# A change to a kernel

A Trainium2 kernel in raw Bass. Each change is traced through the code before it is run; then its result is given, and at the end why.

## The inputs

From the reference program:

~~~python
D_MODEL = 2048
BATCH = 1
SEQ = 256
DEPTH = 1
PLE_DIM = 256
ATTN_HEADS = 16
ATTN_KV_HEADS = 4
ATTN_HEAD_DIM = 64
ATTN_GROUP = ATTN_HEADS // ATTN_KV_HEADS
ATTN_Q_WIDTH = ATTN_HEADS * ATTN_HEAD_DIM
ATTN_KV_WIDTH = ATTN_KV_HEADS * ATTN_HEAD_DIM
WINDOW = 128
ATTN_BLOCK = 128
ROPE_THETA = 10000.0
HGRN_WIDTH = D_MODEL // 2
HGRN_EXPAND = 128
HGRN_HEADS = HGRN_WIDTH // HGRN_EXPAND
HGRN_DK = HGRN_EXPAND
HGRN_DV = HGRN_WIDTH // HGRN_HEADS
HGRN_CHUNK = 64
D_FF = ((8 * D_MODEL + 3 * 256 - 1) // (3 * 256)) * 256
RMS_EPS = 1e-6
IN_SIZES = (ATTN_Q_WIDTH, ATTN_KV_WIDTH, ATTN_KV_WIDTH,
            HGRN_HEADS * HGRN_DK, HGRN_HEADS * HGRN_DK, HGRN_HEADS * HGRN_DV, HGRN_HEADS * HGRN_DV,
            D_MODEL, D_MODEL)
IN_WIDTH = sum(IN_SIZES)
HEAD_DIM = 128
N_HEADS_A = 8
N_HEADS_B = 8
MIX_WIDTH = (N_HEADS_A + N_HEADS_B) * HEAD_DIM
KV_RANK = 256
IDX_HEADS = 16
IDX_DIM = 64
TOPK_MAX = 256
N_BUCKETS = 32
MAX_DISTANCE = 128
D_FF_2 = 5632
EPS = 1e-6
def setup_inputs(seed=0):
    out = dict(first_inputs(seed))
    for name, value in second_inputs(seed + 1).items():
        if name != "x":
            out[name + "_2"] = value
    return out
def setup_inputs(seed=0):
    import zlib
    import numpy as np
    out = dict(_drawn_inputs(seed))
    spreads = {}
    factors = {'hgrn_gnorm': 3.204,
     'g_mix_post': 3.331,
     'g_ffn_pre': 3.302,
     'g_ffn_post': 4.448,
     'g_ple_pre': 8.0,
     'g_ple_post': 4.571,
     'kv_norm_g_2': 8.0,
     'fgate_b_2': 64.0,
     'norm1_g_2': 5.098,
     'norm2_g_2': 8.0,
     'conv_b_2': 7.944,
     'final_g_2': 7.93}
    for name, (base, spread) in spreads.items():
        noise = np.random.default_rng([zlib.crc32(name.encode()), seed]).standard_normal(out[name].shape)
        drawn = base * np.exp(spread * noise) if base else spread * noise
        out[name] = __import__('jax').numpy.asarray(drawn.astype(out[name].dtype))
    for name, factor in factors.items():
        out[name] = (out[name] * factor).astype(out[name].dtype)
    return out
~~~

## The kernel

This version passes the check below. Parts that the changes do not touch are left out, as marked.

~~~python
from contextlib import ExitStack
import numpy as np
import concourse.bass as bass
from concourse import mybir
F32 = mybir.dt.float32
F32R = mybir.dt.float32r
U8 = mybir.dt.uint8
I32 = mybir.dt.int32
ALU = mybir.AluOpType
ACT = mybir.ActivationFunctionType
AX = mybir.AxisListType
P = 128
T = 256
D = 2048
NC = D // P
DFF = 5632
NF = DFF // P
UT = 8
UW = UT * P
RAW = 4
BT = 4
BW = BT * P
SPL = 6
LOOK = 5
# ... lines 25 to 32 stand in the diff
CUT = -2e38
TOPK = 64
LEVELS = [64, 32, 16, 8, 4, 2, 1]
AQ, AK, AV, HQ, HF, HI, HG, GA, GB = 0, 1024, 1280, 1536, 2560, 3584, 4608, 5632, 7680
BQ0, BKV, BIQ, BIK, BIW, FQ, FK, FV, FB = 0, 1024, 1280, 2304, 2368, 2384, 3408, 4432, 5456
# ... lines 38 to 43 left out
PCOL, NPRM = columns([
    ("g_mix_pre", 16), ("g_mix_post", 16), ("g_ffn_pre", 16), ("g_ffn_post", 16), ("g_ple_pre", 16),
# ... lines 46 to 65 left out
def block2_columns():
# ... lines 67 to 69 left out
    for name, base, n in (("aq", BQ0, 8), ("kv", BKV, 2), ("iq", BIQ, 8), ("bq", FQ, 8), ("bk", FK, 8), ("bv", FV, 8)):
        for i in range(n):
            out[name, i] = nat(base, i)
    m = [-1] * P
    m[0:64] = range(BIK, BIK + 64)
    m[64:80] = range(BIW, BIW + 16)
    m[96:104] = range(FB, FB + 8)
# ... lines 77 to 86 stand in the diff
        for name in ("hf", "hq", "hi"):
            keys += [(name, 4 * half + i) for i in range(4)]
    keys += [("ga", i) for i in range(16)]
    for key in keys:
        mix1 += [("w_in", key, c) for c in range(NC)]
    for f, part in ((0, range(8)), (1, range(8, NC))):
        for n in part:
            mix1 += [("w_attn_branch", n, c) for c in range(8)]
        for h in range(4 * f, 4 * f + 4):
            mix1 += [("w_in", ("hg", h), c) for c in range(NC)]
    for n in range(NC + 1):
        if n < NC:
# ... lines 99 to 109 stand in the diff
                out += [(up, NF + made, c) for c in range(NC)]
# ... lines 111 to 127 stand in the diff
        for i in range(8):
            mix2 += [("w_in_2", (name, i), c) for c in range(NC)]
            if name == "bq":
                mix2 += [("w_uk_2", i, c) for c in range(2)]
            if name == "bv":
                mix2 += [("w_uv_2", i, c) for c in range(2)]
    for half in range(2):
        for n in range(NC):
            mix2 += [("w_o_2", n, 8 * half + c) for c in range(8)]
    return [("ws_mix1", mix1), ("ws_ffn1", ffn("w_gate_up", "w_down")), ("ws_ple", ple),
            ("ws_mix2", mix2), ("ws_ffn2", ffn("w_up_2", "w_down_2"))]
def units_of(n):
    return (n + UT - 1) // UT
class Queue:
    def __init__(self, sem):
        self.sem, self.items, self.count, self.seen = sem, [], 0, {}
    def waits(self, waits):
        need = {}
        def walk(w):
            if w is None:
# ... lines 148 to 158 left out
    def __call__(self, fn, *waits, mark=True):
        need = self.waits(waits)
        if mark:
            self.count += 1
        self.items.append((need, fn, (self.sem, 1) if mark else None))
        return (self.sem, self.count) if mark else None
    def dma(self, fn, sem, *waits):
        self.items.append((self.waits(waits), fn, (sem, 16)))
    def emit(self, eng):
        for need, fn, inc in self.items:
            for s, v in need:
                eng.wait_ge(s, v)
            ins = fn(eng)
            if inc:
                ins.then_inc(inc[0], inc[1])
class Slot:
    def __init__(self, ap):
        self.ap, self.free, self.held = ap, [], False
class Ring:
    def __init__(self, aps):
        self.slots, self.n = [Slot(a) for a in aps], 0
    def next(self):
        self.n += 1
        return self.slots[(self.n - 1) % len(self.slots)]
    def has(self, n=1):
        return sum(not s.held for s in self.slots) >= n
    def take(self):
        for _ in self.slots:
            s = self.next()
            if not s.held:
                s.held = True
                return s
        raise AssertionError("no buffer left")
    def give(self, s, free):
        s.held, s.free = False, free
class Later:
    r = None
def program(nc, d, out):
    ctx = ExitStack()
    with ctx:
# ... lines 199 to 202 left out
        pe, act, dve, pool, sp = (Queue(sem(n)) for n in ("s_pe", "s_act", "s_dve", "s_pool", "s_sp"))
# ... lines 204 to 206 left out
        X = sb("X", [P, NC, T])
        XS = sb("XS", [P, NC, 2 * T], F32R)
# ... lines 209 to 220 left out
        banks = [ctx.enter_context(nc.psum_tensor(f"bank{i}", [P, 512], F32)) for i in range(8)]
        W = Ring([b[:, :] for b in banks[0:3]])
        S = [Slot(b[:, :]) for b in banks[3:8]]
# ... lines 224 to 239 left out
        def load(queue, name, dst, src, *waits):
            s = sem(name)
            queue.dma(lambda e: e.dma_start(dst, src), s, *waits)
            return (s, 16)
        def tt(o, a, b, op):
            return lambda e: e.tensor_tensor(o, a, b, op)
# ... lines 246 to 253 left out
        def acp(o, a):
            return lambda e: e.copy(o, a)
        def fn_(o, a, f, scale=1.0, bias=None, accum=None):
            def go(e):
                kw = {}
                if bias is not None:
                    kw["bias"] = bias
                if accum is not None:
# ... lines 262 to 264 left out
        def mm(o, l, r, start, stop):
            return lambda e: e.matmul(o, l, r, start=start, stop=stop, skip_group_check=True)
# ... lines 267 to 276 left out
        lo_tok, pe_done = {}, {}
        state = {"fetch": 0, "split": 0, "tile": 0, "batch": -1, "late": 0}
        sides, tasks = [], []
        def fetch_unit(u):
# ... lines 281 to 284 left out
            sp.dma(lambda e: e.dma_start(raw[:, r, :], src), raw_sem[r],
                   lo_tok[(u - RAW + 1) * (UT // BT) - 1] if u >= RAW else None)
        def split_batch(b):
# ... lines 288 to 293 left out
            free = pe_done[b - SPL] if b >= SPL else None
            t = act(acp(hi[:, s, :], src), (raw_sem[u % RAW], 16 * (u // RAW + 1)), free)
            lo_tok[b] = dve(tt(lo[:, s, :], src, hi[:, s, :].bitcast(F32), ALU.subtract), t, free)
        def step(whole=True):
            state["late"] = 0
            for g in (list(tasks) if whole else []):
                if next(g, "end") == "end":
                    tasks.remove(g)
            for g in list(sides):
                if next(g, "end") == "end":
                    sides.remove(g)
        def settle(cond):
            n = 0
            while not cond():
                step()
                n += 1
                assert n < 500, "nothing moves"
        def finish():
            settle(lambda: not tasks and not sides)
        def finish_tasks():
            settle(lambda: not tasks)
        def next_tile():
            b, pos = tile_batch[state["tile"]]
            state["tile"] += 1
            if b != state["batch"]:
                state["batch"] = b
                while state["split"] <= min(b + LOOK, nbatch - 1):
                    split_batch(state["split"])
                step(b % (UT // BT) == 0)
# ... lines 323 to 345 stand in the diff
            for _ in range(n):
                yield
        def evict_to(bank, tok, o, free=None, r=None, scale=None):
            while not TMP.has():
                yield
            s = TMP.take()
            t = act(acp(s.ap, bank.ap[:, T:2 * T]), tok, s.free)
# ... lines 353 to 356 left out
            if r is not None:
                while r.r is None or state["late"] >= 2:
                    yield
                state["late"] += 1
                if scale is None:
# ... lines 362 to 365 left out
        def evict_u(bank, tok, r=None):
# ... lines 367 to 371 left out
        def split_to(dst, src, g, tok, free):
            h, l = dst[:, 0:T], dst[:, T:2 * T]
            if g is None:
                t = act(acp(h, src), tok, free)
# ... lines 376 to 380 left out
        def now(gen):
            while True:
                try:
                    next(gen)
                except StopIteration as e:
                    return e.value
        def split_bank(dst, src, bank, tok, free):
            h = dst[..., 0:T]
            t = act(acp(h, src), tok, free)
# ... lines 390 to 393 left out
        class Squares:
            def __init__(self, n=NC):
                self.slot, self.tok, self.left, self.end = ACC.next(), None, n, None
            def add(self, src, tok):
                s = SQ.next()
                self.left -= 1
                t = act(fn_(s.ap, src, ACT.Square), tok, s.free)
                if self.tok is None:
                    self.tok = pool(cp(self.slot.ap, s.ap), t, self.slot.free)
                elif self.left:
# ... lines 404 to 409 left out
        def rms(squares, n, bank):
            r = RT.next()
            p = bank.ap[:, 0:T]
            s, t = squares.end
            pe(mm(p, ones, squares.slot.ap, True, False), squares.tok, bank.free, mark=False)
            t = pe(mm(p, ones, s.ap, False, True), t)
# ... lines 416 to 426 left out
        def roots_next():
            act(fn_(small[:, 95:96], const("eps"), ACT.Sqrt))
        def rms_later(squares, n, bank, holder):
            def go():
# ... lines 431 to 437 stand in the diff
                bank.held = False
            return go()
        def table(tok_list, tensor, base=0):
            def rhs(i):
                settle(lambda: tok_list[i] is not None)
                return tensor[:, base + i, :], tok_list[i]
            return rhs
        def hold(queues, tok):
            for q in queues:
                q.items.append((q.waits([tok]), lambda e: e.nop(), None))
        t_prm = load(sp, "s_prm", prm[:, :], d["prm"])
        t_xs = []
        for q in range(4):
            t_xs.append(load(sp, f"s_x{q}", X[:, 4 * q:4 * q + 4, :], d["x"][:, 4 * q:4 * q + 4, :]))
            if q < 3:
                fetch_unit(q)
        t_cst = load(sp, "s_cst", cst[:, :], d["cst"])
# ... lines 455 to 459 left out
        xs_tok = []
        x_free = []
        for c in range(NC):
            xs_tok.append(now(split_to(XS[:, c, :], X[:, c, :], col("g_mix_pre", c), t_xs[c // 4], None)))
# ... lines 464 to 466 left out
        def squares_side():
            for c in range(NC):
                t = sq.add(X[:, c, :], t_xs[c // 4])
                yield
            x_free.extend([xs_tok[-1], t])
        sides.append(squares_side())
        xrhs = table(xs_tok, XS)
# ... lines 474 to 482 left out
        a_ka = [region(o_ + 2048 + 256 * i, 256) for i in range(2)]
# ... lines 484 to 493 left out
        t_lf = load(sp, "s_lvl", lvl_f, d["lvl"].rearrange("p n t -> p (n t)"))
        posi = a_pos.bitcast(I32)
        t_pos = load(sp, "s_pos", posi, d["positions"].to_broadcast([P, T]))
# ... lines 497 to 499 left out
        TWO_PI = 2.0 * np.pi
# ... lines 501 to 518 left out
        def rotation_side():
            yield from pause(6)
# ... lines 521 to 527 left out
            t_lvl.append(dve(cp(lvl[:, :, :].rearrange("p n t -> p (n t)"), lvl_f), t_lf))
        sides.append(rotation_side())
# ... lines 530 to 533 left out
        def bounds_side():
            yield from pause(18)
# ... lines 536 to 547 left out
        sides.append(bounds_side())
        z = nc.dram_tensor("t5rows", [8, P, 512], F32, kind="Internal").ap()
        oh = a_oh[0:32, :]
        t5s = a_t5[0:8, :]
        t_oh = load(sp, "s_oh", oh, d["onehot"])
        t5c = prm[0:32, PCOL["t5"][0]:PCOL["t5"][1]]
# ... lines 554 to 563 stand in the diff
        def ev_rope(key, outs, i):
            def go(bank, tok):
                t = yield from evict_to(bank, tok, outs[i], None, pre)
                kv[key, i] = t
                if i == 0:
                    return
                a, b = outs
                while "t" not in rot:
                    yield
                while not U.has(4):
                    yield
                m = [U.take() for _ in range(4)]
                t1 = pool(tt(m[0].ap, b, a_sin, ALU.mult), t, kv[key, 0], m[0].free, rot["t"])
                t2 = pool(tt(m[1].ap, a, a_sin, ALU.mult), m[1].free)
                t3 = dve(tt(m[2].ap, a, a_cos, ALU.mult), t, m[2].free, rot["t"])
                t4 = dve(tt(m[3].ap, b, a_cos, ALU.mult), m[3].free)
                yield
                yield
                for j in range(4):
                    src, base = slice(32 * j, 32 * j + 32), 64 * (j % 2)
                    t5_ = dve(tt(outs[j // 2][base:base + 32, :], m[2].ap[src, :], m[0].ap[src, :], ALU.subtract),
                              t1, t2, t3, t4)
                    t6 = dve(tt(outs[j // 2][base + 32:base + 64, :], m[3].ap[src, :], m[1].ap[src, :], ALU.add),
                             t1, t2, t3, t4)
                    if j == 1:
                        yield
                for x in m:
                    U.give(x, [t6])
                kv[key] = [t5_, t6]
# ... lines 593 to 599 stand in the diff
            for k in range(2):
                t2 = pe(tr(b.ap[:, k * P:(k + 1) * P], u.ap[:, k * P:(k + 1) * P], ident), t, b.free)
            U.give(u, [t2])
            yield
            yield
            t3 = act(acp(dst, b.ap[:, 0:2 * P].rearrange("p (k n) -> p k n", k=2)), t2, free)
            b.free, b.held = [t3], False
            done(t3)
        def ev_turned(dst, r, free, done):
            def go(bank, tok):
                u, t = yield from evict_u(bank, tok, r)
                yield
                yield from turned(u, t, dst, S[4], free, done)
            return go
        def softmax(s_ap, H, tok, sc_, sink=None):
            st, nm, sm, es = (sc_[:, 2 * H * i:2 * H * i + 2 * H] for i in range(4))
            t1 = dve(lambda e: e.tensor_reduce(st[:, 0:H], s_ap[:, :, 0:P], AX.X, ALU.max), tok)
            t2 = dve(lambda e: e.tensor_reduce(st[:, H:2 * H], s_ap[:, :, P:3 * P], AX.X, ALU.max), tok)
            if sink is not None:
# ... lines 619 to 622 left out
            if sink is not None:
                t4 = dve(tt(v(es), v(nm), sk, ALU.add), t3)
            yield from pause(GAP[H - 1][0])
# ... lines 626 to 630 left out
            if sink is not None:
                t5 = act(fn_(es, es, ACT.Exp), t4)
            yield from pause(GAP[H - 1][1])
            if sink is not None:
# ... lines 635 to 640 left out
            yield from pause(GAP[H - 1][2])
            return t7
        def turn_probs(s_ap, pt_ap, bks, tok, free):
            for h, b in enumerate(bks):
                for i, c in enumerate((0, P, 2 * P)):
# ... lines 646 to 648 left out
            for h, b in enumerate(bks):
                t2 = act(acp(pt_ap[:, h, :], b.ap[:, 0:3 * P]), t, free)
                b.free = [t2]
            yield from pause(GAP[len(bks) - 1][3])
# ... lines 653 to 656 left out
        def attention_side(w):
            sa, pa, bks = a_s[w], a_pt[w], S[2 * w:2 * w + 2]
            pt_free, s_free = [], []
            for x in range(w, 8, 2):
                gp, j = x // 4, x % 4
                rows = slice(64 * (j % 2), 64 * (j % 2) + 64)
                while not all(k in kv for k in (("q", 2 * gp), ("q", 2 * gp + 1), "k", ("v", 0), ("v", 1))):
                    yield
                yield from pause(8 if x == 1 else 1)
                for i, b in enumerate(bks):
                    g = 2 * gp + i
                    for (q0, kn, o) in ((0, P, 0), (P, 2 * P, P)):
                        t = pe(mm(b.ap[:, o:o + kn], a_qa[g][j // 2][rows, q0:q0 + P], a_ka[j // 2][rows, 0:kn],
                                  True, True), kv["q", g], kv["k"], b.free)
                yield from pause(3)
# ... lines 672 to 735 left out
        def hgrn_side(f):
# ... lines 737 to 764 left out
            toks = [htok[h, x] for h in heads for x in ("q", "k", "v")]
# ... lines 766 to 815 left out
            def places(n):
# ... lines 817 to 824 left out
                before = at[n - 1].get("c")
# ... lines 826 to 849 left out
            for k in range(2):
                b = S[k]
                for i2 in range(2):
# ... lines 853 to 855 left out
                    pe(mm(o[:, 0:P], v0, st4[:, 2 * i, :], True, True), t4, b.free, toks, mark=False)
                    pe(mm(o[:, P:T], v0, st01[:, i, :], True, False), mark=False)
                    t = pe(mm(o[:, P:T], v1, st4[:, 2 * i + 1, :], False, True))
                sqs.append([t, b])
# ... lines 860 to 863 left out
            for k, (tk, b) in enumerate(sqs):
                oq = A["q"][:, 512 * k:512 * k + 512]
                sqb = A["b"][:, 512 * k:512 * k + 512]
                t5_ = act(acp(oq, b.ap), tk, qk_free)
# ... lines 868 to 871 left out
            for k, (t5_, sqb, oq) in enumerate(sqs):
                b = S[2 + k]
                sqs[k] = (pe(mm(b.ap, ones, sqb, True, True), t5_, b.free), sqb, oq)
            yield
            yield
            for k, (tk, sqb, oq) in enumerate(sqs):
                b = S[2 + k]
# ... lines 879 to 883 left out
            for k, (tk, sqb, oq) in enumerate(sqs):
# ... lines 885 to 913 left out
        def ev_ga(n):
            def go(bank, tok):
                t = yield from evict_to(bank, tok, X[:, n, :], x_free, pre)
                yield
                ga_tok[n] = act(fn_(X[:, n, :], X[:, n, :], ACT.Sigmoid), t)
# ... lines 919 to 928 stand in the diff
            for i in range(2):
                group(xrhs, NC, ev_rope(("q", g), a_qa[g], i))
        for f in range(2):
            for ev in (ev_hf, ev_hq, ev_hi):
                for i in range(4):
                    group(xrhs, NC, ev(4 * f + i))
            sides.append(hgrn_side(f))
        for n in range(NC):
            group(xrhs, NC, ev_ga(n))
# ... lines 938 to 944 left out
        def ev_wa(n):
            def go(bank, tok):
                u, t = yield from evict_u(bank, tok)
                ga_tok[n] = t = dve(tt(X[:, n, :], X[:, n, :], u.ap, ALU.mult), t, ga_tok[n])
# ... lines 949 to 951 left out
        mx_tok = [None] * NC
        def ev_wb(n):
            def go(bank, tok):
# ... lines 955 to 960 left out
                m_tok[n] = dve(tt(X[:, n, :], X[:, n, :], u.ap, ALU.add), t, ga_tok[n])
                U.give(u, [m_tok[n]])
            return go
        def merged_side(free):
            for c in range(0, NC, 3):
                part = [n for n in range(c, min(c + 3, NC))]
                while any(m_tok[n] is None for n in part):
                    yield
                both = [split_to(XS[:, n, :], X[:, n, :], None, m_tok[n], free) for n in part]
                for g in both:
                    next(g)
                yield
                for n, g in zip(part, both):
                    mx_tok[n] = now(g)
        for f, part in ((0, range(8)), (1, range(8, NC))):
            for n in part:
                group(table(ya_tok, HS), 8, ev_wa(n))
            for h in range(4 * f, 4 * f + 4):
                group(xrhs, NC, ev_hg(h))
        for n in range(NC + 1):
            if n < NC:
                last_gb = group(xrhs, NC, ev_gb(n))
            if n == NC - 1:
                sides.append(merged_side(last_gb))
            if n:
                last_wb = group(table(yh_tok, HS, 8), 8, ev_wb(n - 1))
# ... lines 987 to 989 left out
        arena1 = [att_done, hdone[0], hdone[1], yh_tok[7]]
        t_p = load(pool, "s_p", pbuf, d["p"], arena1)
        def p_split(slot, free):
            return [now(split_to(HS[:, slot + i, :], pbuf[:, i, :], None, t_p, free)) for i in range(2)]
        def proj(n, slot, bank):
            for k in range(2):
                o = bank.ap[:, T * k:T * k + T]
                for c in range(2):
                    wh, wl, u, ends = next_tile()
                    h, l = HS[:, slot + c, 0:T], HS[:, slot + c, T:2 * T]
                    pe(mm(o, wh, h, c == 0, False), lo_tok[u], p_tok, bank.free, mark=False)
                    pe(mm(o, wh, l, False, False), mark=False)
                    t = pe(mm(o, wl, h, False, c == 1))
                    if ends:
                        pe_done[u] = t
            def evict():
                yield from pause(3 + n % 8 // 2)
                er_tok[n] = er_tok[n + 1] = act(
                    acp(ER[:, n:n + 2, :].rearrange("p c t -> p (c t)"), bank.ap), t, arena1)
                bank.free = [er_tok[n]]
            bank.free = None
            tasks.append(evict())
        Y = region(0, NC * T).rearrange("p (c t) -> p c t", c=NC)
        y_tok = [None] * NC
        def ev_post(n, gname, squares, free):
            def go(bank, tok):
                t = yield from evict_to(bank, tok, Y[:, n, :], free)
                t2 = squares.add(Y[:, n, :], t)
                yield
                y_tok[n] = dve(ts(Y[:, n, :], Y[:, n, :], col(gname, n), None, ALU.mult), t2)
            return go
        def add_post(squares, gnext, xs_free, x_tok, filler):
            finish_tasks()
            filler(0)
            r = now(rms(squares, D, S[4]))
            nxt = Squares()
            toks, part = [None] * NC, {}
            def produce():
                for c in range(NC + 2):
                    if c < NC:
                        t = dve(tt(Y[:, c, :], Y[:, c, :], r.ap, ALU.mult), r.tok, y_tok[c])
                        t = pool(tt(X[:, c, :], X[:, c, :], Y[:, c, :], ALU.add), t, x_tok)
                        part[c] = act(fn_(XS[:, c, 0:T], X[:, c, :], ACT.Identity, scale=col(gnext, c)), t, xs_free)
                    if c > 1:
                        h, l = XS[:, c - 2, 0:T], XS[:, c - 2, T:2 * T]
                        toks[c - 2] = dve(stt(l, X[:, c - 2, :], col(gnext, c - 2), h.bitcast(F32),
# ... lines 1036 to 1038 left out
                y_tok[:] = [toks[-1]] * NC
            def squares_later():
                while toks[-1] is None:
                    yield
                for c in range(NC):
                    nxt.add(X[:, c, :], toks[c])
                    yield
            g = produce()
            for n in range(AHEAD):
# ... lines 1048 to 1051 left out
                next(g)
            sides.extend([g, squares_later()])
            return nxt, toks
        def no_filler(i):
            pass
# ... lines 1057 to 1067 stand in the diff
        nxt, xs_tok = add_post(post, "g_ffn_pre", last, t_x, filler1)
        def ffn(nxt, xs_tok, pre, mid, down, hs_free):
            rhs = table(xs_tok, XS)
            hs_tok = [None] * 16
            last_up = [None]
            def pair(i, free):
                slot = i % 16
                eg, eu = mid(i, slot, free, hs_tok)
                hs_tok[slot] = None
# ... lines 1077 to 1084 stand in the diff
            for pi, (a, b) in enumerate(PARTS):
                while made < min(b + 1, NF):
                    pair(made, hs_free)
                    made += 1
                def rhs_h(i, a=a):
                    slot = (a + i) % 16
                    settle(lambda: hs_tok[slot] is not None)
                    return HS[:, slot, :], hs_tok[slot]
                n = 0
# ... lines 1094 to 1101 stand in the diff
        def gated(u, t, keep):
            while not U.has():
                yield
            s = U.take()
# ... lines 1106 to 1121 left out
        def mid1(i, slot, free, hs_tok):
# ... lines 1123 to 1127 left out
            def up(bank, tok):
                v, t = yield from evict_u(bank, tok, pre1)
                yield from times_gate(v, t, keep, slot, free, hs_tok)
            return gate, up
        post1 = Squares()
        def down1(n, pi):
            def go(bank, tok):
                if pi == 0:
# ... lines 1136 to 1140 left out
                if pi == 2:
# ... lines 1142 to 1146 left out
        last_up, hs_free = ffn(nxt, xs_tok, pre1, mid1, down1, last_wb)
        def filler2(i):
            if i == 0:
                p_tok[:] = p_split2
            proj(8 + 2 * i, 12, S[i])
        p_split2 = p_split(12, hs_free)
        pre2 = Later()
        nxt, xs_tok = add_post(post1, "g_ple_pre", last_up, None, filler2)
        post2 = Squares()
        def ev_ple(n, free):
            def go(bank, tok):
                u, t = yield from evict_u(bank, tok, pre2)
                yield
                t = act(fn_(u.ap, u.ap, ACT.Sigmoid), t)
                yield
                while er_tok[n] is None:
                    yield
                t = dve(tt(Y[:, n, :], u.ap, ER[:, n, :], ALU.mult), t, er_tok[n], free)
                U.give(u, [t])
                t = post2.add(Y[:, n, :], t)
                yield
# ... lines 1168 to 1176 stand in the diff
        b_iq = region(0, 2048).rearrange("p (c t) -> p c t", c=8)
        b_bk = b_iq
        b_bq = region(2048, 2048).rearrange("p (c t) -> p c t", c=8)
        b_bv = region(4096, 2048).rearrange("p (t n) -> p t n", t=2)
        b_ql = region(6144, 4096).rearrange("p (c t) -> p c t", c=16)
# ... lines 1182 to 1199 left out
        ar_free = [xs_tok, y_tok]
        rhs = table(xs_tok, XS)
        mt, plain = {}, {}
        def ev_misc(bank, tok):
            t = yield from evict_to(bank, tok, b_misc, ar_free, pre3)
            ta = dve(cp(b_ki[0:64, :], b_misc[0:64, :]), t, ar_free)
# ... lines 1206 to 1216 left out
            yield from pause(2)
            t1 = act(fn_(aa, aa, ACT.Exp), t1)
            yield from pause(2)
            t1 = dve(ts(aa, aa, 1.0, None, ALU.add), t1)
            yield from pause(2)
            t1 = act(fn_(aa, aa, ACT.Ln), t1)
            yield from pause(2)
            t = dve(tt(zz, zz, aa, ALU.subtract), t, t1)
            t = dve(lambda e: e.tensor_tensor_scan(b_misc[rows, :], const("ones", 0, T, rows), zz, 0.0,
                                                   ALU.mult, ALU.subtract), t)
            U.give(u, [t])
            U.give(v, [t])
# ... lines 1229 to 1235 stand in the diff
            yield
            for k in range(2):
                t2 = pe(tr(b.ap[:, k * P:(k + 1) * P], b_misc[:, k * P:(k + 1) * P], ident), t, b.free)
            yield
            yield
            for k in range(2):
                dve(ts(b_wi[:, 16 * k:16 * k + 16], b.ap[:, k * P + 64:k * P + 80], 0.03125, None, ALU.mult), t2)
                t3 = dve(ts(b_cum8[k], b.ap[:, k * P + 96:k * P + 104], -1.0, None, ALU.mult), ar_free)
            b.free, b.held = [t3], False
            mt["wi"] = t3
        def ev_plain(key, o, free, scale=None, r=pre3):
            def go(bank, tok):
                plain[key] = yield from evict_to(bank, tok, o, free, r, scale)
            return go
        def ev_wait(key, o, wait, free, scale=None):
            def go(bank, tok):
                while wait not in mt:
                    yield
                plain[key] = yield from evict_to(bank, tok, o, mt[wait], pre3, scale)
            return go
        kvs = Squares(2)
        def ev_kv(i):
            def go(bank, tok):
                t = yield from evict_to(bank, tok, b_c[:, i, :], ar_free, pre3)
                kvs.add(b_c[:, i, :], t)
                plain["kv", i] = t
                if i == 0:
# ... lines 1263 to 1269 stand in the diff
                for k in range(2):
                    t2 = dve(stt(b_c[:, k, :], b_c[:, k, :], col("kvg", k), r.ap, ALU.mult, ALU.mult),
                             r.tok, plain["kv", k], kvs.end[1])
                mt["c"] = t2
# ... lines 1274 to 1281 left out
                t4 = act(acp(b_ct, b.ap.rearrange("p (q r) -> p q r", q=2)), t3, ar_free)
                b.free, b.held = [t4], False
# ... lines 1284 to 1286 left out
        def ev_aq(i):
            def go(bank, tok):
                u, t = yield from evict_u(bank, tok, pre3)
                yield
                aq_tok[i] = yield from split_to(HS[:, 8 + i, :], u.ap, None, t, last)
                U.give(u, [aq_tok[i]])
            return go
        def index_side():
            while not all(k in mt for k in ("ki", "wi")):
                yield
            t_acc = [ar_free, ar_free]
            relu_free = [ar_free, ar_free]
            at = {}
            for x in range(18):
# ... lines 1301 to 1314 left out
                if 0 <= h < 16:
                    b = S[h % 4]
# ... lines 1317 to 1319 left out
                if h < 16:
                    c, rows = h // 2, slice(64 * (h % 2), 64 * (h % 2) + 64)
                    while ("iq", c) not in plain:
                        yield
                    b = S[h % 4]
                    for (q0, kn, o) in ((0, P, 0), (P, 2 * P, P)):
                        at[h] = pe(mm(b.ap[:, o:o + kn], b_iq[rows, c, q0:q0 + P], b_ki[rows, 0:kn], True, True),
                                   plain["iq", c], mt["ki"], b.free)
                    mt["iq_pe"] = at[h]
                yield from pause(IXA)
            mt["iq_read"] = [mt["iq_pe"]]
            t = dve(tt(b_w[0], b_sc, const("causal"), ALU.add), t_acc, ar_free)
            prev = [t, t]
            for n in range(TOPK // 8):
                a, o = b_w[n % 2], b_w[(n + 1) % 2]
                tm = []
                for i in range(2):
                    part = slice(P * i, P * i + P * (i + 1))
                    m8 = b_max[:, 8 * i:8 * i + 8]
                    tm.append(dve(lambda e, m8=m8, a=a, part=part: e.max(m8, a[:, part]), prev[i], ar_free))
                for i in range(2):
                    part = slice(P * i, P * i + P * (i + 1))
                    m8 = b_max[:, 8 * i:8 * i + 8]
                    prev[i] = dve(lambda e, m8=m8, a=a, o=o, part=part: e.match_replace(
                        o[:, part], m8, a[:, part], TAKEN), tm[i], ar_free)
                yield from pause(IXB)
# ... lines 1346 to 1348 left out
        def bias_load(h, free):
            s = sem(f"s_bias{h}")
            dst = b_bias[h % 2]
            for i in range(2):
                src = bass.AP(tensor=z.tensor, offset=h * P * 512 + 255 - P * i, ap=[[511, P], [1, P * (i + 1)]])
                o = dst[:, P * i:P * i + P * (i + 1)]
                pool.dma(lambda e, o=o, src=src: e.dma_start(o, src), s, t5["z"], free)
            return (s, 32)
        def dsa_side(w):
            while not all(k in mt for k in ("sel", "c", "ct")):
                yield
            sc_ = small[:, 40 + 16 * w:56 + 16 * w]
# ... lines 1361 to 1366 stand in the diff
                for (q0, kn, o) in ((0, P, 0), (P, 2 * P, P)):
                    for k in range(2):
                        t = pe(mm(b.ap[:, o:o + kn], b_ql[:, 2 * h + k, q0:q0 + P], b_c[:, k, 0:kn],
                                  k == 0, k == 1), plain["ql", h, 0], plain["ql", h, 1], mt["c"], b.free)
# ... lines 1371 to 1381 left out
                b2 = S[2 * w + 1]
                for k in range(2):
                    o = b2.ap[:, T * k:T * k + T]
                    c0, c1_ = (b_ct[:, q, k * P:(k + 1) * P] for q in range(2))
                    pe(mm(o[:, 0:P], c0, pa[:, 0, 0:P], True, True), t, mt["ct"], b2.free, mark=False)
                    pe(mm(o[:, P:T], c0, pa[:, 0, P:2 * P], True, False), mark=False)
                    t2 = pe(mm(o[:, P:T], c1_, pa[:, 0, 2 * P:3 * P], False, True))
# ... lines 1389 to 1404 left out
        def fox_side(w):
            sa, pa, b = f_s[w], f_pt[w], S[w]
# ... lines 1407 to 1411 left out
            yield from pause(4 * w)
            for h in range(w, 8, 4):
                while ("bv", h) not in plain:
                    yield
                for (q0, kn, o) in ((0, P, 0), (P, 2 * P, P)):
                    pe(mm(b.ap[:, o:o + kn], b_bq[:, h, q0:q0 + P], b_bk[:, h, 0:kn], True, False),
                       plain["bq", h], plain["bk", h], b.free, mark=False)
                    t = pe(mm(b.ap[:, o:o + kn], ident[96:104, 96 + h:97 + h].to_broadcast([8, P]),
# ... lines 1420 to 1432 left out
                pe(mm(o[:, 0:P], v0, pa[:, 0, 0:P], True, True), t, plain["bv", h], b.free, mark=False)
                pe(mm(o[:, P:T], v0, pa[:, 0, P:2 * P], True, False), mark=False)
                t2 = pe(mm(o[:, P:T], v1, pa[:, 0, 2 * P:3 * P], False, True))
                pt_free = [t2]
                yield
                yield
                while "uv" not in mt:
# ... lines 1440 to 1451 stand in the diff
            group(rhs, NC, ev_aq(i))
        for w in range(2):
            sides.append(dsa_side(w))
        for i in range(8):
            group(rhs, NC, ev_plain(("bq", i), b_bq[:, i, :], ar_free, float(P ** -0.5)))
            for k in range(2):
                def rhs_q(c, i=i):
                    settle(lambda: aq_tok[i] is not None)
                    return HS[:, 8 + i, :], aq_tok[i]
                uk = group(rhs_q, 1, ev_plain(("ql", i, k), b_ql[:, 2 * i + k, :], ar_free, r=None))
        mt["uk"] = uk
        for i in range(8):
            group(rhs, NC, ev_wait(("bk", i), b_bk[:, i, :], "iq_read", None))
        for w in range(4):
            sides.append(fox_side(w))
        for i in range(8):
            settle(lambda: "sel" in mt)
            last = group(rhs, NC, ev_turned(b_bv[:, :, i * P:(i + 1) * P], pre3, [mt["sel"]],
                                            lambda t, i=i: plain.__setitem__(("bv", i), t)))
            def rhs_o(c, i=i):
                settle(lambda: ol_tok[i] is not None)
                return HS[:, 2 * i + c, :], ol_tok[i]
            uv = group(rhs_o, 2, ev_uv(i))
        mt["uv"] = uv
        settle(lambda: ("dsa", 0) in mt and ("dsa", 1) in mt)
# ... lines 1477 to 1481 left out
        xs_tok = [None] * NC
        xs_free = last
        sq2 = Squares()
        def ev_o1(n):
            def go(bank, tok):
                u, t = yield from evict_u(bank, tok)
                t = dve(tt(u.ap, u.ap, Y2[:, n, :], ALU.add), t, y_tok[n])
                t = dve(tt(X[:, n, :], X[:, n, :], u.ap, ALU.add), t)
                U.give(u, [t])
                yield
                sq2.add(X[:, n, :], t)
                xs_tok[n] = yield from split_to(XS[:, n, :], X[:, n, :], col("norm2", n), t, xs_free)
            return go
        for n in range(NC):
            group(table(mix_tok, HS), 8, ev_o0(n))
        def fox_rhs(i):
            settle(lambda: mix_tok[8 + i] is not None)
            return HS[:, 8 + i, :], mix_tok[8 + i]
        for n in range(NC):
            last_wb = group(fox_rhs, 8, ev_o1(n))
# ... lines 1502 to 1515 left out
        def mid2(i, slot, free, hs_tok):
# ... lines 1517 to 1521 left out
            def up(bank, tok):
                v, t = yield from conv(bank, tok, NF + i)
                yield from times_gate(v, t, keep, slot, free, hs_tok)
            return gate, up
        sq3 = Squares()
        x_tok = [None] * NC
        def down2(n, pi):
            def go(bank, tok):
                u, t = yield from evict_u(bank, tok)
                x_tok[n] = t = dve(tt(X[:, n, :], X[:, n, :], u.ap, ALU.add), t, x_tok[n])
                U.give(u, [t])
                if pi == 2:
                    yield
                    t = sq3.add(X[:, n, :], t)
                    yield
                    x_tok[n] = dve(ts(X[:, n, :], X[:, n, :], col("final", n), None, ALU.mult), t)
            return go
        ffn(sq2, xs_tok, pre4, mid2, down2, last_wb)
        finish()
        r = now(rms(sq3, D, S[4]))
        s_out = sem("s_out")
# ... lines 1543 to 1554 stand in the diff
        @block.sync
        def _(eng):
            sp.emit(eng)
        @block.tensor
        def _(eng):
            pe.emit(eng)
        @block.scalar
        def _(eng):
            act.emit(eng)
        @block.vector
        def _(eng):
            dve.emit(eng)
        @block.gpsimd
        def _(eng):
            pool.emit(eng)
# ... lines 1570 to 1587 left out
def level_masks():
    s, t = np.arange(P)[:, None], np.arange(P)[None, :]
    out = np.zeros((P, len(LEVELS) + 1, P), np.float32)
    for i, m in enumerate(LEVELS):
# ... lines 1592 to 1604 left out
def pack_tiles(tiles, mats, cols):
# ... lines 1606 to 1608 left out
    for i, (name, key, c) in enumerate(tiles):
        u, pos = i // UT, i % UT
        m = mats[name]
        if name in ("w_uk_2",):
            w[u, :, pos, :] = m[key][:, c * P:(c + 1) * P]
        elif name in ("w_uv_2",):
            w[u, :, pos, :] = m[key][c * P:(c + 1) * P, :]
        elif name in cols:
            if (name, key) not in cache:
                cache.clear()
                idx = np.array(cols[name][key])
                full = np.zeros((m.shape[0], P), np.float32)
                full[:, idx >= 0] = m[:, idx[idx >= 0]]
                cache[name, key] = full
            w[u, :, pos, :] = cache[name, key][c * P:(c + 1) * P]
        else:
            w[u, :, pos, :] = m[c * P:(c + 1) * P, key * P:(key + 1) * P]
# ... lines 1626 to 1653 left out
    arrays.update(prm=prm, cst=constants(), lvl=level_masks(), onehot=bucket_rows(),
                  x=feature_major(a["x"][0]), p=feature_major(a["p"][0, 0]),
                  positions=np.ascontiguousarray(a["positions"]))
# ... lines 1657 to 1665 left out
~~~

## The check

Each version is built for the chip and then run in the instruction-level simulator with its race detector on. The run must end, and the outputs must be finite and agree with the reference within bounds. A version can fail by a data race, a semaphore race, a deadlock, NaN or inf, wrong values, a read of memory that it has not written, or a refusal by the build. The simulator fills memory that was never written with NaN and refuses most reads of bytes that still belong to an earlier tile.

## Change 1, to the kernel above

~~~diff
--- before.py
+++ after.py
@@ -25,8 +25,10 @@
 NU = 8
 PARTS = [(0, 15), (15, 30), (30, 44)]
 EPS = 1e-6
+ALONE = 6
+DSA = [0, 0]
 GAP = [[2, 2, 3, 2], [3, 3, 4, 2]]
-AHEAD = 6
+AHEAD = 7
 IXA, IXB = 2, 2
 NEG = -1e30
 TAKEN = -3e38
@@ -77,10 +79,11 @@
     out["misc",] = m
     return out
 def tile_lists():
-    def abreast(name, keys):
-        return [(name, key, c) for c in range(NC) for key in keys]
-    mix1 = abreast("w_in", [("k", 0), ("k", 1), ("v", 0)])
-    keys = [("v", 1)]
+    def abreast(name, keys, a=0, b=NC):
+        both = [(name, key, c) for c in range(a, b - ALONE) for key in keys]
+        return both + [(name, key, c) for key in keys for c in range(b - ALONE, b)]
+    mix1 = abreast("w_in", [("k", 0), ("k", 1), ("v", 0), ("v", 1)])
+    keys = []
     for g in range(4):
         keys += [("q", g, 0), ("q", g, 1)]
     for half in range(2):
@@ -99,11 +102,11 @@
             mix1 += [("w_in", ("gb", n), c) for c in range(NC)]
         if n:
             mix1 += [("w_hgrn_branch", n - 1, c) for c in range(8)]
-    mix1 += abreast("w_out", range(3))
-    for n in range(3, NC):
+    mix1 += abreast("w_out", range(4))
+    for n in range(4, NC):
         mix1 += [("w_out", n, c) for c in range(NC)]
     def ffn(up, down):
-        out, made = abreast(up, [0, NF, 1]) + [(up, NF + 1, c) for c in range(NC)], 2
+        out, made = abreast(up, [0, NF, 1, NF + 1]), 2
         for a, b in PARTS:
             while made < min(b + 1, NF):
                 out += [(up, made, c) for c in range(NC)]
@@ -111,17 +114,17 @@
                 made += 1
             for n in range(NC):
                 if (b, n) == (NF, 0):
-                    out += [(down, m, c) for c in range(a, b) for m in range(3)]
-                elif b != NF or n > 2:
+                    out += abreast(down, range(4), a, b)
+                elif b != NF or n > 3:
                     out += [(down, n, c) for c in range(a, b)]
         return out
     def proj(a, b):
         return [("w_ple_proj", n, c) for n in range(a, b) for c in range(2)]
     mix1 += proj(0, 8)
-    ple = proj(8, NC) + abreast("w_ple_gate", range(3))
-    ple += [("w_ple_gate", n, c) for n in range(3, NC) for c in range(NC)]
-    mix2 = abreast("w_in_2", [("misc",), ("iq", 0), ("iq", 1)])
-    keys = [("iq", i) for i in range(2, 8)] + [("kv", i) for i in range(2)] + [("aq", i) for i in range(8)]
+    ple = proj(8, NC) + abreast("w_ple_gate", range(4))
+    ple += [("w_ple_gate", n, c) for n in range(4, NC) for c in range(NC)]
+    mix2 = abreast("w_in_2", [("misc",), ("iq", 0), ("iq", 1), ("iq", 2)])
+    keys = [("iq", i) for i in range(3, 8)] + [("kv", i) for i in range(2)] + [("aq", i) for i in range(8)]
     for key in keys:
         mix2 += [("w_in_2", key, c) for c in range(NC)]
     for name in ("bq", "bk", "bv"):
@@ -323,23 +326,27 @@
             ends = state["tile"] == len(tile_batch) or tile_batch[state["tile"]][0] != b
             part = slice(pos * P, (pos + 1) * P)
             return hi[:, b % SPL, part], lo[:, b % SPL, part], b, ends
-        def groups(rhs, n, evicts, bks=None):
-            bks = bks or [W.next() for _ in evicts]
-            settle(lambda: all(b.free is not None for b in bks))
-            toks = [None] * len(bks)
-            for i in range(n):
-                for k, bank in enumerate(bks):
-                    wh, wl, u, ends = next_tile()
-                    ap, t = rhs(i)
-                    last = i == n - 1
-                    pe(mm(bank.ap, wh, ap, i == 0, False), lo_tok[u], t, bank.free if i == 0 else None, mark=False)
-                    toks[k] = pe(mm(bank.ap[:, T:2 * T], wl, ap[:, 0:T], False, last), mark=last or ends)
-                    if ends:
-                        pe_done[u] = toks[k]
-            for bank, tok, evict in zip(bks, toks, evicts):
-                bank.free = None
-                tasks.append(evict(bank, tok))
-            return toks[-1]
+        def idle(bank):
+            return not bank.held and bank.free is not None
+        def groups(rhs, n, evicts):
+            bks = [W.next() for _ in evicts[:3]] + S[4:][:len(evicts) - 3]
+            settle(lambda: all(idle(b) for b in bks))
+            alone = ALONE if len(evicts) > 1 else n
+            order = [(i, k) for i in range(n - alone) for k in range(len(bks))]
+            order += [(i, k) for k in range(len(bks)) for i in range(n - alone, n)]
+            for i, k in order:
+                bank = bks[k]
+                wh, wl, u, ends = next_tile()
+                ap, t = rhs(i)
+                last = i == n - 1
+                pe(mm(bank.ap, wh, ap, i == 0, False), lo_tok[u], t, bank.free if i == 0 else None, mark=False)
+                tok = pe(mm(bank.ap[:, T:2 * T], wl, ap[:, 0:T], False, last), mark=last or ends)
+                if ends:
+                    pe_done[u] = tok
+                if last:
+                    bank.free = None
+                    tasks.append(evicts[k](bank, tok))
+            return tok
         def group(rhs, n, evict):
             return groups(rhs, n, [evict])
         def pause(n):
@@ -431,7 +438,7 @@
                 while squares.left:
                     yield
                 yield from pause(5)
-                while bank.held:
+                while not idle(bank):
                     yield
                 bank.held = True
                 holder.r = yield from rms(squares, n, bank)
@@ -554,10 +561,10 @@
         t5 = {}
         def table_side():
             yield from pause(5)
-            t = pe(mm(S[4].ap[0:8, :], t5c, oh, True, True), t_oh, S[4].free)
+            t = pe(mm(S[3].ap[0:8, :], t5c, oh, True, True), t_oh, S[3].free)
             yield from pause(3)
-            t = act(acp(t5s, S[4].ap[0:8, :]), t)
-            S[4].free = [t]
+            t = act(acp(t5s, S[3].ap[0:8, :]), t)
+            S[3].free = [t]
             t5["z"] = load(pool, "s_z", z, t5s.unsqueeze(1).to_broadcast([8, P, 512]), t)
         sides.append(table_side())
         kv = {}
@@ -593,7 +600,7 @@
             return go
         def turned(u, t, dst, bank, free, done):
             b = bank
-            while b.held:
+            while not idle(b):
                 yield
             b.held = True
             yield
@@ -919,10 +926,9 @@
             return go
         def ev_v(i):
             return ev_turned(a_vt[:, :, i * P:(i + 1) * P], pre, None, lambda t: kv.__setitem__(("v", i), t))
-        groups(xrhs, NC, [ev_rope("k", a_ka, 0), ev_rope("k", a_ka, 1), ev_v(0)])
+        groups(xrhs, NC, [ev_rope("k", a_ka, 0), ev_rope("k", a_ka, 1), ev_v(0), ev_v(1)])
         hold((pe,), t_cst)
         sides.append(rms_later(sq, D, S[4], pre))
-        group(xrhs, NC, ev_v(1))
         for w in range(2):
             sides.append(attention_side(w))
         for g in range(4):
@@ -1057,11 +1063,11 @@
         post = Squares()
         p_tok = []
         t_x = None
-        groups(table(mx_tok, XS), NC, [ev_post(n, "g_mix_post", post, arena1) for n in range(3)])
+        groups(table(mx_tok, XS), NC, [ev_post(n, "g_mix_post", post, arena1) for n in range(4)])
         roots_next()
         t_x = load(pool, "s_xagain", X[:, :, :], d["x"], mx_tok)
         p_tok = p_split(14, last_wb)
-        for n in range(3, NC):
+        for n in range(4, NC):
             last = group(table(mx_tok, XS), NC, ev_post(n, "g_mix_post", post, arena1))
         def filler1(i):
             proj(2 * i, 14, S[i])
@@ -1077,8 +1083,7 @@
                 group(rhs, NC, eg)
                 last_up[0] = group(rhs, NC, eu)
             (g0, u0), (g1, u1) = (mid(i, i, hs_free, hs_tok) for i in range(2))
-            groups(rhs, NC, [g0, u0, g1])
-            group(rhs, NC, u1)
+            last_up[0] = groups(rhs, NC, [g0, u0, g1, u1])
             sides.append(rms_later(nxt, D, S[4], pre))
             settle(lambda: pre.r is not None)
             made = 2
@@ -1094,8 +1099,8 @@
                 if b == NF:
                     settle(lambda: None not in hs_tok)
                     roots_next()
-                    groups(rhs_h, b - a, [down(n, pi) for n in range(3)])
-                    n = 3
+                    groups(rhs_h, b - a, [down(n, pi) for n in range(4)])
+                    n = 4
                 for n in range(n, NC):
                     hs_free = group(rhs_h, b - a, down(n, pi))
             return last_up[0], hs_free
@@ -1168,9 +1173,9 @@
                 y_tok[n] = dve(ts(Y[:, n, :], Y[:, n, :], col("g_ple_post", n), None, ALU.mult), t)
             return go
         rhs = table(xs_tok, XS)
-        groups(rhs, NC, [ev_ple(n, xs_tok) for n in range(3)])
+        groups(rhs, NC, [ev_ple(n, xs_tok) for n in range(4)])
         sides.append(rms_later(nxt, D, S[4], pre2))
-        for n in range(3, NC):
+        for n in range(4, NC):
             last = group(rhs, NC, ev_ple(n, xs_tok))
         pre3 = Later()
         nxt, xs_tok = add_post(post2, "norm1", last, None, no_filler)
@@ -1229,7 +1234,7 @@
             mt["ncum"] = t
             yield
             b = S[4]
-            while b.held:
+            while not idle(b):
                 yield
             b.held = True
             yield
@@ -1263,7 +1268,7 @@
                     return
                 yield
                 b = S[4]
-                while b.held:
+                while not idle(b):
                     yield
                 b.held = True
                 r = yield from rms(kvs, T, b)
@@ -1361,6 +1366,7 @@
             sa, pa, b = b_s[w], b_pt[w], S[2 * w]
             bt = bias_load(w, [mt["sel"]])
             s_free, pt_free = [], []
+            yield from pause(DSA[w])
             for h in range(w, 8, 2):
                 while ("ql", h, 1) not in plain:
                     yield
@@ -1440,12 +1446,11 @@
                     yield
                 mix_tok[8 + h] = yield from split_bank(HS[:, 8 + h, :], o, b, t2, mt["uv"])
             mt["fox", w] = [mix_tok[8 + h], t2]
-        groups(rhs, NC, [ev_misc] + [ev_plain(("iq", i), b_iq[:, i, :], ar_free) for i in range(2)])
+        groups(rhs, NC, [ev_misc] + [ev_plain(("iq", i), b_iq[:, i, :], ar_free) for i in range(3)])
         sides.append(rms_later(nxt, D, S[4], pre3))
-        for i in range(2, 8):
+        sides.append(index_side())
+        for i in range(3, 8):
             group(rhs, NC, ev_plain(("iq", i), b_iq[:, i, :], ar_free))
-            if i == 2:
-                sides.append(index_side())
         for i in range(2):
             group(rhs, NC, ev_kv(i))
         for i in range(8):
@@ -1543,12 +1548,12 @@
         O = region(0, NC * T).rearrange("p (c t) -> p c t", c=NC)
         before = [r.tok, x_tok, [mt["fox", w] for w in range(4)], xs_tok]
         for q in range(8):
+            made = []
             for c in (2 * q, 2 * q + 1):
                 eng = pool if c % 3 == 2 else dve
-                t = eng(tt(O[:, c, :], X[:, c, :], r.ap, ALU.mult), before)
-                before.append(t)
+                made.append(eng(tt(O[:, c, :], X[:, c, :], r.ap, ALU.mult), before))
             c = slice(2 * q, 2 * q + 2)
-            sp.dma(lambda e, c=c: e.dma_start(out[:, c, :], O[:, c, :]), s_out, before)
+            sp.dma(lambda e, c=c: e.dma_start(out[:, c, :], O[:, c, :]), s_out, made)
         sp.items.append(([(s_out, 128)], lambda e: e.nop(), None))
         assert state["tile"] == len(tile_batch)
         block = ctx.enter_context(nc.Block())
~~~

### Trace

1. The hunks in order:
- Constants: `ALONE = 6`, `DSA = [0, 0]`, and `AHEAD` 6 to 7.
- `tile_lists`: `abreast` gains a range and a tail, and three-wide sets become four-wide.
- `groups`: up to three W banks plus `S[4]`, with evictions queued inside the loop. New `idle`.
- `rms_later`, `turned`, misc and kv waits use `idle`.
- `table_side` moves from `S[4]` to `S[3]`.
- Call sites for k/v, w_out, FFN, ple and `w_in_2` widen to four.
- `dsa_side` gains `pause(DSA[w])`, and `index_side` is appended earlier.
- Output stores wait on `made` instead of `before`.

2. Does bank selection still work for narrow calls? `S` has five slots, so `S[4:]` is one slot. With one evict the slice is `[:-2]`, which is empty; with three it is `[:0]`, also empty; with four it is `[:1]`, giving `S[4]`. The two lists match the evict count.

3. Does the packed tile order equal the consumed order? For NC = 16 and four keys, `abreast` gives c 0..9 interleaved (40 tiles), then key by key c 10..15 (24 tiles), 64 in all. `order` has `n - alone` = 10, so i 0..9 over k 0..3, then k with i 10..15. For the last down part, a = 30 and b = 44: `abreast(down, range(4), 30, 44)` interleaves c 30..37 and then runs 38..43 per key. `groups` has n = 14, so i 0..7 interleaved and then 8..13. These agree. With one evict, `alone = n`, so i runs 0..n-1, including n = 1 for `rhs_q` and n = 2 for `rhs_o`.

4. Are keys dropped or doubled? mix1 has k0, k1, v0, v1 once, and `group(xrhs, NC, ev_v(1))` is gone. w_out has 0..3, then 4..15. `up` has 0, NF, 1, NF+1, matching g0, u0, g1, u1. Down uses `n > 3` with `n = 4`. Gate has 0..3, then 4..15. mix2 has misc, iq0, iq1, iq2, then iq3..7. Every count is kept, so the final assert on `state["tile"]` holds.

5. Accumulation flags: each bank starts at i == 0 with `start` true and stops at its own i == n-1. Interleaved chains lie in different banks, so one bank's start cannot clear another's written bits; the Trainium skill's PSUM page confines the clearing to the bank containing the output. Within a chain the second matmul goes to columns T:2T after the first wrote all 512 columns.

6. `idle` tests `free is not None`, but `groups` sets `bank.free = None` only at the last tile. Can a side take `S[4]` while it accumulates? Its printed users are `rms_later`, `turned`, misc, kv, and direct `rms` calls.
- First call: `rms_later` is appended afterwards. `ev_v(0)`, queued mid-loop, must pass `evict_u(..., pre)` first, and `pre.r` is unset.
- FFN, ple and `w_in_2`: each `rms_later` is appended after its wide call, and `ev_misc` waits on `pre3`.
- Last down part: `pre.r` was settled long before, and down evictions do not use `S[4]`.
- w_out: attention uses `S[0..3]`, and the printed HGRN uses `S[0..3]`. Any use in its left-out lines is not judged. `table_side` would have been such an intruder at its fifth pause, and it now writes `S[3]`.

7. `table_side` on `S[3]`: its matmul comes after five pauses and its copy three later. The first wide call has 64 tiles, or 16 batches, and sides step in each batch. `attention_side(1)` touches `S[2:4]` only after k, v and the first two q values exist, and it takes `b.free`, which is the copy's token by then. Closed.

8. Does the `rms_later` wait on `idle(S[4])` form a cycle, since the fourth eviction itself waits for the same `r`? `evict_to` takes TMP and issues the high-half copy before `while r.r is None`. If bank and TMP are both released before that wait, all four proceed. The release is in lines 353-356, left out. Old code already had W banks refilled before `pre` existed (v1 reused a bank before `rms_later` was appended), so the bank was released before the r wait. Whether TMP is also given there is not visible. U has at least four slots, since `U.has(4)` must succeed, so four `ev_ple` evictions each get one. FFN already held g0, u0, g1, u1 before `pre`.

9. `hold((pe,), t_cst)` follows the wide call. Could an eviction queued inside it issue a transpose on `ident` before the hold? The transposes lie beyond `pre`, which needs `ones` and is appended after the hold. Closed.

10. Evictions now start while other banks still run. `ev_ple` and `ev_misc` write the Y or region area under `xs_tok` or `ar_free`, lists that may hold None while `produce` runs. The first eviction is queued after bank 0's i = 15, and `rhs(15)` settles until `toks[15]` exists. `produce` fills in order, so all sixteen tokens are known. For w_out, `arena1` is fixed beforehand. `t_x` reloads X only after all of `mx_tok`.

11. `ev_rope` for i = 1 reads `kv[key, 0]`. The k0 task is queued earlier and so resumes first in a step; even with `late >= 2`, k0 claims the first place. Its token is stored before k1 reads it.

12. `AHEAD = 7` runs one more `next(g)`. `produce` makes NC + 2 = 18 trips and yields in eight of them, so seven are within range. How `filler` indices follow from n is in lines 1048-1051, left out; four fillers cover `S[0..3]` and tiles 0..7 or 8..15. A printed line does not show a fifth call.

13. `index_side` is appended before iq3..7. It waits for ki and wi, then for each `("iq", c)`, and uses `S[h % 4]`. The dsa sides wait for `sel`, so they stay behind it. `pause(0)` yields nothing.

14. Output: each multiply waits on `before`, which covers readers of the old region, r and X. The store of pair q waits on `made`, both multiplies of exactly columns 2q and 2q+1. For q = 1, c = 2 goes to pool and c = 3 to dve, both tokens listed. Eight stores add 128, matching the final wait. Dropping earlier pairs loses no needed order.

15. `last_up[0] = groups(...)` returns the final token of u1 in PE order.

16. Weighing: the riskiest access is the fourth accumulation in `S[4]`, guarded loosely by `idle`. It closes because each `rms_later` is appended after its wide call and `turned` sits behind `pre`. What remains unseen is TMP release, the filler index rule and any use of `S[4]` in HGRN's left-out lines. No printed line leads to a failure, so the forecast is a pass.

Verdict before the run: it passes the check (chance of passing: 77 in 100).

### Result

The version passed the check.

## Why change 1 passed

A near version failed with a data race:

~~~text
PsumBankConflict: PSUM bank conflict (core 0): Activation READ(bank7) and the earlier PE WRITE(bank7) both use PSUM bank 7, partitions 0-31, and nothing orders them: the earlier instruction is PE instruction #81 and engine Activation is only synchronized with PE instructions through #65.
Prior Instruction I-1979 :  PE Matmult out=[dt.float32@bank7_set+256:[[512, 128], [1, 256]]] in=[dt.float32r@XS_set+4608:[[8192, 128], [1, 256]], dt.float32r@lo_set+1920:[[3072, 128], [1, 128]]] start_tensor_calc=False stop_tensor_calc=False tile_size=(128, 128) tile_position=(0, 0)  update:S[s_pe]++1
[cut]
~~~

From that version to this one:

~~~diff
--- before.py
+++ after.py
@@ -27,4 +27,5 @@
 EPS = 1e-6
 ALONE = 6
+DSA = [0, 0]
 GAP = [[2, 2, 3, 2], [3, 3, 4, 2]]
 AHEAD = 7
@@ -561,8 +562,8 @@
         def table_side():
             yield from pause(5)
-            t = pe(mm(S[4].ap[0:8, :], t5c, oh, True, True), t_oh, S[4].free)
+            t = pe(mm(S[3].ap[0:8, :], t5c, oh, True, True), t_oh, S[3].free)
             yield from pause(3)
-            t = act(acp(t5s, S[4].ap[0:8, :]), t)
-            S[4].free = [t]
+            t = act(acp(t5s, S[3].ap[0:8, :]), t)
+            S[3].free = [t]
             t5["z"] = load(pool, "s_z", z, t5s.unsqueeze(1).to_broadcast([8, P, 512]), t)
         sides.append(table_side())
@@ -1366,4 +1367,5 @@
             bt = bias_load(w, [mt["sel"]])
             s_free, pt_free = [], []
+            yield from pause(DSA[w])
             for h in range(w, 8, 2):
                 while ("ql", h, 1) not in plain:
~~~

The riskiest place is the fourth accumulation. `groups` now takes `S[4:][:len(evicts) - 3]`, so the first call, with `ev_v(1)` as its fourth evict, builds a sum in `S[4]`, which is bank 7. Nothing reserves it: `bank.free = None` is set only at the last tile, so `idle` stays true meanwhile.

`table_side` is already in `sides` and steps during that call. It checks neither `idle` nor `held`. In the near version it issued a matmul into `S[4]` and then `act(acp(t5s, S[4].ap[0:8, :]), t)`, which waits only for that matmul.

The message shows the result. Activation reads bank 7, synchronized through PE #65, while PE #81 writes `bank7_set+256`. The count fits #65 as the last matmul of batch 7 (64 tile matmuls and the table's one), which the earlier `split_batch(13)` made Activation wait for through `pe_done[7]`; the table matmul itself comes before it. Its operands fit the fourth bank at i = 9: XS offset 4608 = 9 × 512, and tile 39 lies in batch 9, lo slot 3, position 3, offset 1920. The PSUM page says two engines on one bank and quadrant collide; the message adds that nothing orders this pair.

Here the three `S[3]` lines move the table to bank 6, which the wide call does not use. `attention_side(1)` reaches `S[3]` later and takes `b.free`. In the version before the change, `S[4]` was safe for the table because that call filled only three W banks. The other `S[4]` users wait for `pre` or are appended after the call.

On a chip. No chip run of this version is shown, and a pass in the simulator leaves that open.

The trace in hindsight. The forecast was right. Step 6 decided it by naming `table_side` as the intruder on `S[4]`, and step 7 closed the move to `S[3]`.

Step 8 has a false support: "v1 reused a bank before `rms_later` was appended". In the old code `sides.append(rms_later(sq, D, S[4], pre))` stands before `group(xrhs, NC, ev_v(1))`. The old FFN call is the case that fits: `group(rhs, NC, u1)` came before its `rms_later`.

Step 8 on TMP and bank release, step 12 on filler indices and step 6 on HGRN rested on left-out lines. The pass settles for this build that no deadlock or detected bank conflict follows from them.

To carry over. When an accumulation is widened onto a PSUM bank that side tasks also use, list every side already running during it and check that each one either uses another bank or cannot start before the sum is evicted. A free flag cleared only at the last matmul does not protect the bank.
